# A change to a kernel

A Trainium2 kernel in raw Bass. Each change is traced through the code before it is run; then its result is given, and at the end why.

## The inputs

From the reference program:

~~~python
D_MODEL = 1024
BATCH = 1
SEQ = 512
DEPTH = 2
CHUNK = 64
N_A = DEPTH - DEPTH // 2
N_B = DEPTH // 2
EPS = 1e-6
DN_HEADS = 8
DN_HEAD_DIM = 128
DN_W = DN_HEADS * DN_HEAD_DIM
DN_CONV = 4
SW_Q_HEADS = 16
SW_KV_HEADS = 2
SW_HEAD_DIM = 64
SW_W = SW_Q_HEADS * SW_HEAD_DIM
SW_KV_W = SW_KV_HEADS * SW_HEAD_DIM
WINDOW = 128
WINDOW_CHUNKS = WINDOW // CHUNK
MEM_LEN = 256
MEM_HEADS = 4
MEM_HEAD_DIM = 128
MEM_W = MEM_HEADS * MEM_HEAD_DIM
D_FF = -(-8 * D_MODEL // (3 * 256)) * 256
A_IN = 4 * DN_W + 2 * DN_HEADS + MEM_W
A_OUT = DN_W + MEM_W
B_IN = SW_W + MEM_W
B_OUT = SW_W + MEM_W
kernel_name = 'yoco_gated_deltanet_swa_sink_alibi_memory'
_drawn_inputs = setup_inputs
def setup_inputs(seed: int = 0) -> dict:
    key = jax.random.key(seed)
    ks = iter(jax.random.split(key, 32))
    f32 = jnp.float32
    def nrm(shape, scale):
        return jax.random.normal(next(ks), shape, f32) * scale
    def gain(shape):
        return 1.0 + 0.02 * jax.random.normal(next(ks), shape, f32)
    x = nrm((BATCH, SEQ, D_MODEL), 1.0)
    mem = nrm((BATCH, MEM_LEN, D_MODEL), 1.0)
    a_norm = gain((N_A, D_MODEL))
    a_w_in = nrm((N_A, D_MODEL, A_IN), D_MODEL ** -0.5)
    a_conv = nrm((N_A, DN_CONV, 3 * DN_W), DN_CONV ** -0.5)
    a_A_log = jnp.log(jax.random.uniform(next(ks), (N_A, DN_HEADS), f32, 1.0, 16.0))
    dt = jnp.exp(jax.random.uniform(next(ks), (N_A, DN_HEADS), f32,
                                    math.log(1e-3), math.log(1e-1)))
    a_dt_bias = dt + jnp.log(-jnp.expm1(-dt))
    a_out_norm = gain((N_A, DN_HEAD_DIM))
    a_w_out = nrm((N_A, A_OUT, D_MODEL), A_OUT ** -0.5)
    kv_norm = gain((D_MODEL,))
    w_kv = nrm((D_MODEL, 2 * SW_KV_W), D_MODEL ** -0.5)
    k_norm = gain((SW_HEAD_DIM,))
    b_norm = gain((N_B, D_MODEL))
    b_w_in = nrm((N_B, D_MODEL, B_IN), D_MODEL ** -0.5)
    b_q_norm = gain((N_B, SW_HEAD_DIM))
    b_sinks = nrm((N_B, SW_Q_HEADS), 0.5)
    b_w_out = nrm((N_B, B_OUT, D_MODEL), B_OUT ** -0.5)
    mem_norm = gain((DEPTH, D_MODEL))
    w_mem_kv = nrm((DEPTH, D_MODEL, 2 * MEM_W), D_MODEL ** -0.5)
    mem_q_norm = gain((DEPTH, MEM_HEAD_DIM))
    mem_k_norm = gain((DEPTH, MEM_HEAD_DIM))
    ffn_norm = gain((DEPTH, D_MODEL))
    w_gate_up = nrm((DEPTH, D_MODEL, 2 * D_FF), D_MODEL ** -0.5)
    w_down = nrm((DEPTH, D_FF, D_MODEL), D_FF ** -0.5)
    return dict(x=x, mem=mem, a_norm=a_norm, a_w_in=a_w_in, a_conv=a_conv, a_A_log=a_A_log,
                a_dt_bias=a_dt_bias, a_out_norm=a_out_norm, a_w_out=a_w_out, kv_norm=kv_norm,
                w_kv=w_kv, k_norm=k_norm, b_norm=b_norm, b_w_in=b_w_in, b_q_norm=b_q_norm,
                b_sinks=b_sinks, b_w_out=b_w_out, mem_norm=mem_norm, w_mem_kv=w_mem_kv,
                mem_q_norm=mem_q_norm, mem_k_norm=mem_k_norm, ffn_norm=ffn_norm,
                w_gate_up=w_gate_up, w_down=w_down)
def setup_inputs(seed=0):
    import zlib
    import numpy as np
    out = dict(_drawn_inputs(seed))
    spreads = {}
    factors = {'a_norm': 3.127,
     'a_out_norm': 5.144,
     'kv_norm': 8.0,
     'k_norm': 8.0,
     'b_norm': 8.0,
     'b_q_norm': 8.0,
     'b_sinks': 8.0,
     'mem_norm': 8.0,
     'mem_q_norm': 8.0,
     'mem_k_norm': 8.0,
     'ffn_norm': 2.828}
    for name, (base, spread) in spreads.items():
        noise = np.random.default_rng([zlib.crc32(name.encode()), seed]).standard_normal(out[name].shape)
        drawn = base * np.exp(spread * noise) if base else spread * noise
        out[name] = __import__('jax').numpy.asarray(drawn.astype(out[name].dtype))
    for name, factor in factors.items():
        out[name] = (out[name] * factor).astype(out[name].dtype)
    return out
~~~

## The kernel

This version passes the check below. Parts that the changes do not touch are left out, as marked.

~~~python
import math
from contextlib import ExitStack
import numpy as np
import concourse.bass as bass
from concourse import mybir
F32 = mybir.dt.float32
F32R = mybir.dt.float32r
ALU = mybir.AluOpType
ACT = mybir.ActivationFunctionType
AX = mybir.AxisListType
P = 128
D_MODEL = 1024
SEQ = 512
MEM_LEN = 256
DN_HEADS = 8
DN_W = DN_HEADS * P
MEM_HEADS = 4
MEM_W = MEM_HEADS * P
SW_HEADS = 16
# ... lines 20 to 23 left out
KT = D_MODEL // P
NT = SEQ // P
MT_ = MEM_LEN // P
CAT = (DN_W + MEM_W) // P
# ... lines 28 to 30 left out
QPB = P // SW_DIM
# ... lines 32 to 35 left out
BLOCK0, TILE0 = {}, {}
_b = _n = 0
for _name, _count in _order:
    BLOCK0[_name], TILE0[_name] = _b, _n
# ... lines 40 to 43 left out
OUT_SUB = (CAT // 2, CAT // 2)
# ... lines 45 to 62 left out
(IDENT, ONES, ONES64, TRIU, NEG_LOWER, LEVEL0) = range(6)
# ... lines 64 to 85 left out
(CQ, CK, CV, SZ, QN, KN, TT, ZZ, AT, MM, PM, DD, EG, VB, KBG, KDEC, E0, E1, EC) = range(19)
WS = 19
def yoco_kernel(nc, x, mem, w_stream, w_out, w_down, w_ba, cols_in, squares_in, dist_in, out):
    with ExitStack() as ctx:
# ... lines 90 to 94 left out
        act_hi = sb("act_hi", [P, KT + CAT, SEQ], F32R)
        act_lo = sb("act_lo", [P, KT + CAT, SEQ], F32R)
# ... lines 97 to 100 left out
        kmem = sb("kmem", [P, 2 * MEM_HEADS, MEM_LEN])
# ... lines 102 to 107 left out
        bank = ctx.enter_context(nc.psum_tensor("bank", [P, 8, 512], F32))
        class S:
# ... lines 110 to 118 left out
            block_used = sem("block_used")
# ... lines 120 to 148 left out
            ba_dve = sem("ba_dve")
# ... lines 150 to 154 left out
            c_ready = sem("c_ready")
            sz_done = sem("sz_done")
# ... lines 157 to 159 left out
            rr_done = sem("rr_done")
            qn_done = sem("qn_done")
            kn_done = sem("kn_done")
# ... lines 163 to 167 left out
            gb_done = sem("gb_done")
            eg_done = sem("eg_done")
            dm_pre = sem("dm_pre")
            dm_done = sem("dm_done")
            kb_done = sem("kb_done")
            vtr_done = sem("vtr_done")
# ... lines 174 to 178 left out
            gg_done = sem("gg_done")
            at_done = sem("at_done")
            mt_done = sem("mt_done")
            z_pre = sem("z_pre")
            z_done = sem("z_done")
            t_tr = sem("t_tr")
            t_done = sem("t_done")
# ... lines 186 to 194 left out
            s_done = sem("s_done")
            o_done = sem("o_done")
            osq = sem("osq")
            oss = sem("oss")
            o_ln = sem("o_ln")
            o_rstd = sem("o_rstd")
            o_t1 = sem("o_t1")
            o_t2 = sem("o_t2")
            o_hi = sem("o_hi")
            o_lo = sem("o_lo")
# ... lines 205 to 208 left out
            mq_n = sem("mq_n")
# ... lines 210 to 218 left out
            mq_lo = sem("mq_lo")
# ... lines 220 to 263 left out
        def due(n):
            return not isinstance(n, int) or n > 0
        def at_once(eng):
            eng.wait_ge(S.consts_loaded, 16)
# ... lines 268 to 276 left out
        def w(i):
            return ws[:, i, :]
        def w4(i):
            return ws[:, i, :].rearrange("p (t c) -> p t c", t=NT)
        def sq(i):
            return sq_c[:, i, :]
        def over_tiles(i):
            return sq_c[:, i:i + 1, :].to_broadcast([P, NT, P])
        def col(name, i=0):
            return cols[:, COLS[name] + i:COLS[name] + i + 1]
        def psum(b, n=512):
            return bank[:, b, 0:n]
        def psum4(b):
            return bank[:, b, :].rearrange("p (t c) -> p t c", t=NT)
        def tt(i, t):
            return ws[:, i, t * P:(t + 1) * P]
        result = ws[:, 0:8, :].rearrange("p (t a) c -> p t (a c)", t=NT)
        STORES = ((0, KT // 2), (KT // 2, KT - 1), (KT - 1, KT))
        D = [2, 3, 4, 5, 6, 7]
# ... lines 296 to 299 left out
        BETA, GG, GCUM, GL, EDEC, NBEG, TMP1, TMP2 = range(8)
        def dn(i):
            return dn_s[:, i, :].rearrange("p (h t) -> p h t", h=DN_HEADS)
        def dn_bcast(i, h):
            return dn(i)[:, h, :].unsqueeze(2).to_broadcast([P, NT, P])
# ... lines 305 to 335 left out
        def _(sp):
# ... lines 337 to 379 left out
            for first, end in STORES:
                sp.wait_ge(S.fin_done, end)
                sp.dma_start(out.rearrange("(t p) d -> p t d", p=P)[:, :, first * P:end * P],
                             result[:, :, first * P:end * P]).then_inc(stored, 16)
            sp.wait_ge(stored, 16 * len(STORES))
        @block.gpsimd
        def _(pool):
            def lower(it, c, width):
                pool.wait_ge(S.hi_done, 4 * it + c + 1)
# ... lines 389 to 395 left out
                for j in range(count // 4 * 4, count):
                    lower(0, b0 + j, subtiles(b0 + j))
# ... lines 398 to 404 stand in the diff
                    o_lower(h - 1)
                pool.wait_ge(S.eg_done, h + 1)
                pool.wait_ge(S.qn_done, h + 1)
                nc.gpsimd.tensor_tensor(w(EG), w(EG), w(QN), ALU.mult).then_inc(S.qd_done, 1)
                if following:
                    for j in range(4):
                        lower(h + 1, BLOCK0["dn"] + j + 2, KT)
# ... lines 412 to 416 left out
            turns(pool, DN_HEADS - 1, lambda h: delta(h, True))
            delta(DN_HEADS - 1, False)
            o_lower(DN_HEADS - 1)
            for j in range(2, MEM_HEADS):
                lower(0, BLOCK0["mq0"] + j, KT)
            for name, count in _order[4:]:
# ... lines 423 to 429 stand in the diff
                for k in ks:
                    wsl = slice(k * P, (k + 1) * P)
                    for m, (wt, at) in enumerate(((w_hi, act_hi), (w_hi, act_lo), (w_lo, act_hi))):
# ... lines 433 to 440 stand in the diff
            def transposes4(dst, source):
                for t in range(NT):
                    mm = nc.tensor.transpose(bank[:, dst, t * P:(t + 1) * P], tt(source, t), sq(IDENT))
                return mm
# ... lines 445 to 510 left out
            def key_sums_dn(h):
                pe.wait_ge(S.sq_done, 2 * h + 1)
                nc.tensor.matmul(psum(D[1]), sq(ONES), w(PM), start=True, stop=True).then_inc(S.ss_done, 1)
            def delta(h, fill):
                if h == 0:
                    key_sums_dn(0)
                pe.wait_ge(S.sq_done, 2 * h + 2)
# ... lines 518 to 523 stand in the diff
                if due(h):
                    pe.wait_ge(S.o_ln, h)
                    pe.wait_ge(S.v_done, NT * h)
# ... lines 527 to 537 stand in the diff
                transposes4(D[5], KN).then_inc(S.ktr_done, 1)
                pe.wait_ge(S.kb_done, h + 1)
# ... lines 540 to 559 stand in the diff
                            mm = nc.tensor.matmul(bank[:, D[3 - g], i * P:(i + 1) * P], tt(MM, t), tt(TT, t),
                                                  start=True, stop=True)
                        mm.then_inc(S.p_mm, 1)
                    fill(10 + 2 * k, 11 + 2 * k)
                    for g in range(2):
# ... lines 565 to 568 left out
                        for i, t in enumerate(half_tiles(g)):
                            if k < LEVELS - 1:
                                nc.tensor.matmul(bank[:, D[4 + g], i * P:(i + 1) * P], tt(ZZ, t), tt(PM, t),
                                                 start=True, stop=True)
                            mm = nc.tensor.matmul(bank[:, D[4 + g], (2 + i) * P:(3 + i) * P], tt(PM, t), tt(ZZ, t),
                                                  start=True, stop=True)
                        mm.then_inc(S.tz_mm, 1)
                    fill(11 + 2 * k, 12 + 2 * k)
                pe.wait_ge(S.tz_done, 12 * h + 12)
                pe.wait_ge(S.kbg_done, h + 1)
# ... lines 579 to 585 stand in the diff
                        pe.wait_ge(S.v_done, n)
# ... lines 587 to 593 stand in the diff
                    mm.then_inc(S.v_mm, 1)
                    o_acc = bank[:, D[5], t * P:(t + 1) * P]
# ... lines 596 to 611 stand in the diff
            pe.wait_ge(S.ba_copied, 1)
            for t in range(NT):
                mm = nc.tensor.transpose(bank[:, D[0], t * 16:(t + 1) * 16], ws[0:16, E1, t * P:(t + 1) * P],
                                         sq_c[0:16, IDENT, 0:16])
# ... lines 616 to 630 left out
            def next_heads(h):
                def fill(first, end):
                    for j in range(first // KT, (end - 1) // KT + 1):
                        proj_dn(h + 1, j, range(max(first - KT * j, 0), min(end - KT * j, KT)))
                return fill
            each_head(lambda h: delta(h, next_heads(h)))
            def mem_project(layer, j, ks):
                name = f"mq{layer}"
                if ks[0] == 0:
                    acc_ready(TILE0[name] + j)
                product(0, BLOCK0[name] + j, KT, 0, lambda k: H_AT[layer] + k, psum(j % 2), True, True, ks=ks)
# ... lines 642 to 656 stand in the diff
                    pe.wait_ge(S.mq_sq, u + 1)
                    if due(u):
                        pe.wait_ge(S.mq_ln, u)
                    nc.tensor.matmul(psum(D[0]), sq(ONES), w(2), start=True, stop=True).then_inc(S.mq_ss, 1)
                def scores(j):
                    u = layer * MEM_HEADS + j
                    pe.wait_ge(S.mq_n, u + 1)
                    if due(u):
# ... lines 665 to 671 stand in the diff
                scores(0)
                for j in range(MEM_HEADS):
# ... lines 674 to 678 left out
                    else:
                        if j + 2 == MEM_HEADS:
                            if layer == 0:
                                pe.wait_ge(S.o_lo, DN_HEADS)
# ... lines 683 to 688 left out
                    for m in range(MT_):
                        for t in range(NT):
                            p_t = ws[:, 4:6, :].rearrange("p a c -> p (a c)")[
                                :, t * MEM_LEN + m * P:t * MEM_LEN + (m + 1) * P]
                            mm = nc.tensor.transpose(bank[:, D[4] + m, t * P:(t + 1) * P], p_t, sq(IDENT))
# ... lines 694 to 699 stand in the diff
                    for m in range(MT_):
                        mm = nc.tensor.matmul(psum(D[1]), vmem[:, u, m * P:(m + 1) * P], w(6 + m),
                                              start=(m == 0), stop=(m == MT_ - 1))
# ... lines 703 to 716 stand in the diff
                    if hidden and first:
                        product(i, c + 1, sub[1], sub[0], act_of, psum(j), False, True, ks=range(sub[1] - 1))
                        pe.wait_ge(S.f_lo, hidden)
                        product(i, c + 1, sub[1], sub[0], act_of, psum(j), False, True, ks=range(sub[1] - 1, sub[1]))
                        return
                    product(i, c + 1, sub[1], sub[0], act_of, psum(j), False, True)
# ... lines 723 to 734 left out
            def turn_result(k):
                pe.wait_ge(S.acc_free, TILE0[LAST] + k + 1)
# ... lines 737 to 846 left out
            for u in range(SW_HEADS // QPB):
                following = u + 1 < SW_HEADS // QPB
# ... lines 849 to 863 left out
        def _(act):
            def a(out_, in_, func, **kw):
                return nc.scalar.activation(out_, in_, func, **kw)
            def upper(it, c):
                b = 4 * it + c
                if isinstance(b, int) and b >= N_BLOCKS:
                    return
                width = subtiles(b if isinstance(b, int) else c + 4) * P
                s = c % RING
                act.wait_ge(raw_loaded[s], 16 * it + 16 * (c // RING) + 16)
                if due(b - RING + 1):
                    act.wait_ge(S.block_used, b - RING + 1)
                a(w_hi[:, s, 0:width], w_raw[:, s, 0:width], ACT.Copy).then_inc(S.hi_done, 1)
# ... lines 877 to 909 left out
            def mem_keys(layer):
                for j in range(MEM_HEADS):
# ... lines 912 to 919 left out
                    act.wait_ge(S.acc_free, TILE0[f"mem{layer}"] + 2 * j + 2)
# ... lines 921 to 932 left out
            a(st[:, 8:12], st[:, 2:6], ACT.Ln, scale=1.0 / D_MODEL, bias=col("eps")).then_inc(S.x_ln, 1)
            act.wait_ge(S.x_ln, 1)
            a(st[:, 8:12], st[:, 8:12], ACT.Exp, scale=-0.5).then_inc(S.x_rstd, 1)
            act.wait_ge(S.x_rstd, 1)
            act.wait_ge(S.x_raw_tr, KT)
            for t in range(NT):
                a(rows(0, t), rows(0, t), ACT.Copy, scale=st[:, 8 + t:9 + t]).then_inc(S.x_scaled, 1)
            act.wait_ge(S.ba_loaded, 16)
            a(ba_w[:, 0, :], w(E0)[:, 0:KT * 16], ACT.Copy).then_inc(S.ba_hi, 1)
            mem_keys(1)
            for k in range(KT):
                act.wait_ge(S.x_tr, k + 1)
                a(act_hi[:, k, :], psum(D[k % 4]), ACT.Copy, scale=col("a_norm", k)).then_inc(S.x_evac_hi, 1)
            def conv_tile(h, j):
                c = BLOCK0["dn"] + j
                upper(h, c + 2)
# ... lines 949 to 954 stand in the diff
            ba_ps = bank[:, D[0], 0:NT * 16].rearrange("p (t c) -> p c t", t=NT)
            a(dn(TMP1), ba_ps[:, 0:DN_HEADS, :], ACT.Exp, scale=-1.0).then_inc(S.ba_act, 1)
            a(st[:, 16:24], cols[:, COLS["a_log"]:COLS["a_log"] + DN_HEADS], ACT.Exp).then_inc(S.ba_act, 1)
            act.wait_ge(S.ba_dve, 2)
            a(dn(GL), dn(GL), ACT.Exp, scale=-1.0).then_inc(S.ba_act, 1)
            act.wait_ge(S.ba_act, 3)
            a(dn(GL), dn(GL), ACT.Ln, bias=sq_c[:, ONES, 0:1]).then_inc(S.ba_act, 1)
            conv_tile(0, 0)
            act.wait_ge(S.ba_dve, 7)
            a(dn_s[:, GL, :], bank[:, D[2], 0:32], ACT.Exp).then_inc(S.ba_act, 1)
            a(dn(EDEC), dn(TMP1), ACT.Exp).then_inc(S.ba_act, 1)
            a(dn(TMP2), dn(GCUM), ACT.Exp).then_inc(S.ba_act, 1)
            def silu_qk(h):
                act.wait_ge(S.acc_free, TILE0["dn"] + 4 * h + 2)
                a(ws[:, CQ:CK + 1, :], ws[:, CQ:CK + 1, :], ACT.Silu).then_inc(S.c_ready, 1)
            def silu_v(h):
                act.wait_ge(S.acc_free, TILE0["dn"] + 4 * h + 3)
                a(w(CV), w(CV), ACT.Silu).then_inc(S.c_ready, 1)
            def square_k(h):
                act.wait_ge(S.c_ready, 2 * h + 1)
                if due(h):
                    act.wait_ge(S.tz_mm, 12 * h)
                a(w(PM), w(CK), ACT.Square).then_inc(S.sq_done, 1)
            def square_q(h):
                if due(h):
                    act.wait_ge(S.o_done, h)
                a(w(E0), w(CQ), ACT.Square).then_inc(S.sq_done, 1)
            def rr_k(h):
# ... lines 983 to 1019 stand in the diff
                    square_q(h + 1)
                    rr_k(h + 1)
                act.wait_ge(S.oss, h + 1)
                a(w(E1), psum(D[2]), ACT.Ln, scale=1.0 / P, bias=col("eps")).then_inc(S.o_ln, 1)
                act.wait_ge(S.o_ln, h + 1)
                a(w(E1), w(E1), ACT.Exp, scale=-0.5).then_inc(S.o_rstd, 1)
            conv_tile(0, 1)
            a(act_hi[:, 16:18, :].rearrange("p a (b c) -> p (a b) c", c=P),
              cols[:, COLS["pick"]:COLS["pick"] + DN_HEADS].unsqueeze(2).to_broadcast([P, DN_HEADS, P]),
              ACT.Copy).then_inc(S.pick_done, 1)
            conv_tile(0, 2)
            act.wait_ge(S.rw_mm, 1)
            a(act_hi[:, 18, :], psum(D[3]), ACT.Copy).then_inc(S.rw_hi, 1)
# ... lines 1033 to 1040 left out
            def mem_square(layer, j):
                act.wait_ge(S.acc_free, TILE0[f"mq{layer}"] + j + 1)
                if due(layer * MEM_HEADS + j):
                    act.wait_ge(S.mq_n, layer * MEM_HEADS + j)
# ... lines 1045 to 1052 left out
            def mem_attention(layer):
# ... lines 1054 to 1056 left out
                def rstd_q(j):
                    u = layer * MEM_HEADS + j
                    act.wait_ge(S.mq_ss, u + 1)
                    a(w(2), psum(D[0]), ACT.Ln, scale=1.0 / P, bias=col("eps")).then_inc(S.mq_ln, 1)
                    act.wait_ge(S.mq_ln, u + 1)
                    a(w(2), w(2), ACT.Exp, scale=-0.5, bias=col("ln_q")).then_inc(S.mq_rstd, 1)
# ... lines 1063 to 1066 left out
                for j in range(MEM_HEADS):
# ... lines 1068 to 1073 left out
                    if due(u):
                        act.wait_ge(S.mq_p, u)
                    for t in range(NT):
# ... lines 1077 to 1082 stand in the diff
                    a(w(6), psum(D[4]), ACT.Copy).then_inc(S.mq_pt, 1)
                    if j + 2 < MEM_HEADS:
                        square(j + 2)
                    act.wait_ge(S.mq_o, u + 1)
                    a(act_hi[:, cat_tile(layer, KT + j), :], psum(D[1]), ACT.Copy).then_inc(S.mq_hi, 1)
            mem_attention(0)
            def residual(name, gain, r, last):
# ... lines 1090 to 1097 stand in the diff
                            continue
                        act.wait_ge(S.acc_free, TILE0[name] + k + 1)
                        q = KT * r + k
# ... lines 1101 to 1103 left out
                        at_once(act)
                        nc.scalar.activation(act_hi[:, H_NEXT[name] + k, :], xT[:, k, :], ACT.Copy,
                                             scale=gain(k)).then_inc(S.r_hi, 1)
# ... lines 1107 to 1112 left out
            def result_out(k):
                act.wait_ge(S.fin_tr, k + 1)
                a(result[:, :, k * P:(k + 1) * P], psum4(D[k % 4]), ACT.Copy).then_inc(S.fin_done, 1)
            def rstd(r):
                act.wait_ge(S.r_ss, r + 1)
                a(w(R_T), psum(D[0]), ACT.Ln, scale=1.0 / D_MODEL, bias=col("eps")).then_inc(S.r_ln, 1)
                act.wait_ge(S.r_ln, r + 1)
                a(w(R_T), w(R_T), ACT.Exp, scale=-0.5).then_inc(S.r_done, 1)
            def ffn(layer):
                for half in range(2):
                    c = BLOCK0[f"up{layer}{half}"]
                    def pair(it, j):
# ... lines 1125 to 1127 left out
                        act.wait_ge(S.acc_free, 4 * it + TILE0[f"up{layer}{half}"] + 2 * j + 1)
# ... lines 1129 to 1183 left out
            for u in range(SW_HEADS // QPB):
                following = u + 1 < SW_HEADS // QPB
                if following:
                    sw_rstd_q(u + 1)
                for e in range(QPB):
                    n = 2 * u + e
                    act.wait_ge(S.sw_nm, n + 1)
                    for t in range(NT):
                        a(swp(e)[:, t, SW_DIM:], swp(e)[:, t, SW_DIM:], ACT.Exp,
                          bias=st[:, 36 + 4 * e + t:37 + 4 * e + t], accum_out=st[:, 44 + 4 * e + t:45 + 4 * e + t]).then_inc(S.sw_exp, 1)
                    a(st[:, 52 + 4 * e:56 + 4 * e], st[:, 36 + 4 * e:40 + 4 * e], ACT.Exp,
                      bias=col("sinks", n)).then_inc(S.sw_exp, 1)
# ... lines 1196 to 1212 left out
        def _(dve):
            V = nc.vector
            def mul(out_, x_, y_):
                return V.tensor_tensor(out_, x_, y_, ALU.mult)
            def sub(out_, x_, y_):
                return V.tensor_tensor(out_, x_, y_, ALU.subtract)
            def stt(out_, x_, scalar, y_, op0, op1):
                return V.scalar_tensor_tensor(out=out_, in0=x_, scalar=scalar, in1=y_, op0=op0, op1=op1)
# ... lines 1221 to 1266 left out
            def conv_tile(h, j):
# ... lines 1268 to 1270 left out
                else:
                    dve.wait_ge(S.block_used, 4 * h + BLOCK0["dn"] + 4)
                    if due(h):
                        dve.wait_ge(S.sz_done, h)
                    cp(w(EC), psum(1)).then_inc(S.acc_free, 1)
            def conv_tap(h, j, d):
# ... lines 1277 to 1280 left out
                stt(w(CQ + j)[:, d:], psum(j % 2)[:, 0:SEQ - d], conv_w(h, j, 3 - d), w(CQ + j)[:, d:],
                    ALU.mult, ALU.add).then_inc(S.cv_conv if d < 3 else S.acc_free, 1)
# ... lines 1283 to 1286 left out
            cp(ws[0:16, E1, :], bank[0:16, D[3], :]).then_inc(S.ba_copied, 1)
            dve.wait_ge(S.ba_act, 1)
            V.tensor_tensor(dn(TMP2), ba_ps[:, DN_HEADS:, :], over_t("dt"), ALU.add).then_inc(S.ba_dve, 1)
            dve.wait_ge(S.ba_dve, 1)
            stt(dn(GL), dn(TMP2), -1.0, dn(TMP2), ALU.mult, ALU.max).then_inc(S.ba_dve, 1)
            V.tensor_scalar(dn(TMP1), dn(TMP1), 1.0, None, ALU.add).then_inc(S.ba_dve, 1)
            dve.wait_ge(S.ba_dve, 3)
            V.reciprocal(dn(BETA), dn(TMP1)).then_inc(S.ba_dve, 1)
            dve.wait_ge(S.ba_act, 4)
            stt(dn(TMP2), dn(TMP2), 0.0, dn(GL), ALU.max, ALU.add).then_inc(S.ba_dve, 1)
            dve.wait_ge(S.ba_dve, 5)
            stt(dn(GG), dn(TMP2), -1.0, st[:, 16:24].unsqueeze(2).to_broadcast([P, DN_HEADS, NT]),
                ALU.mult, ALU.mult).then_inc(S.ba_g, 1)
            V.memset(w(KBG), 0.0).then_inc(S.rw_cols, 1)
            dve.wait_ge(S.rw_cols, 1)
            dve.wait_ge(S.ba_g, 1)
            for half, source in enumerate((GG, BETA)):
                for part in range(2):
                    cp(row_cols(half)[:, :, 32 * part:32 * part + DN_HEADS],
                       dn(source).rearrange("p h t -> p t h")).then_inc(S.rw_cols, 1)
            conv_tile(0, 0)
            dve.wait_ge(S.ba_cum, 1)
            cp(dn_s[:, GCUM, :], bank[:, D[1], 0:32]).then_inc(S.ba_dve, 1)
            dve.wait_ge(S.ba_dve, 6)
# ... lines 1311 to 1347 stand in the diff
                        dve.wait_ge(S.p_mm, n + g + 1)
                        own = slice(SEQ // 2 * g, SEQ // 2 * (g + 1))
                        mul(w(PM)[:, own].rearrange("p (t c) -> p t c", c=P),
                            bank[:, D[3 - g], 0:SEQ // 2].rearrange("p (t c) -> p t c", c=P),
                            sq_c[:, LEVEL0 + k:LEVEL0 + k + 1, :].to_broadcast([P, NT // 2, P])).then_inc(S.p_done, 1)
                    for g in range(2):
                        dve.wait_ge(S.tz_mm, n + g + 1)
                        own = slice(SEQ // 2 * g, SEQ // 2 * (g + 1))
                        if k < LEVELS - 1:
                            both = ws[:, TT:ZZ + 1, own]
                            sub(both, both, bank[:, D[4 + g], :].rearrange("p (a c) -> p a c", a=2)
# ... lines 1359 to 1366 stand in the diff
                    dve.wait_ge(S.v_mm, NT * h + t + 1)
                    cp(tt(E0, t), bank[:, D[3], 0:P]).then_inc(S.v_done, 1)
                    if t == NT - 1:
                        break
                    fill(2, t + 1)
                    dve.wait_ge(S.s_mm, 3 * h + t + 1)
                    if t == 0:
                        cp(state[:], bank[:, D[4], 0:P]).then_inc(S.s_done, 1)
                    else:
                        dve.wait_ge(S.s_done, 3 * h + t)
# ... lines 1377 to 1389 stand in the diff
            for half in range(2):
                part = slice(P // 2 * half + 32, P // 2 * (half + 1))
                sub(act_hi[part, 18, :], bank[part, D[3], :], act_hi[part, 18, :].bitcast(F32)).then_inc(S.rw_done, 1)
            conv_tile(0, 3)
            normed_k(0)
            turns(dve, DN_HEADS - 1, lambda h: delta(h, lambda j, d=None: conv_tap(h + 1, j, d) if d else
                                                     conv_tile(h + 1, j)))
            def mem_raw(layer, j):
                dve.wait_ge(S.block_used, BLOCK0[f"mq{layer}"] + j + 1)
# ... lines 1399 to 1404 stand in the diff
            def mem_attention(layer):
                def normed(j):
                    u = layer * MEM_HEADS + j
                    dve.wait_ge(S.mq_rstd, u + 1)
                    if u == 0:
                        dve.wait_ge(S.o_t2, DN_HEADS)
# ... lines 1411 to 1417 stand in the diff
                    u = layer * MEM_HEADS + j
                    dve.wait_ge(S.mq_sc, u + 1)
                    if due(2 * u):
                        dve.wait_ge(S.mq_max, 2 * u)
                    V.tensor_reduce(st[:, 24:28], bank[:, D[2]:D[2] + 2, :].rearrange("p a (b c) -> p (a b) c", b=2),
                                    AX.X, ALU.max).then_inc(S.mq_max, 1)
                    dve.wait_ge(S.mq_max, 2 * u + 1)
                    V.tensor_scalar(st[:, 28:32], st[:, 24:28], -1.0, None, ALU.mult).then_inc(S.mq_max, 1)
# ... lines 1426 to 1428 left out
                    V.reciprocal(st[:, 32:36], st[:, 32:36]).then_inc(S.mq_rcp, 1)
                    dve.wait_ge(S.mq_rcp, u + 1)
                    p4 = ws[:, 4:6, :].rearrange("p a (b c) -> p (a b) c", b=2)
                    mul(p4, p4, st[:, 32:36].unsqueeze(2).to_broadcast([P, NT, MEM_LEN])).then_inc(S.mq_p, 1)
# ... lines 1433 to 1436 left out
                    if j + 2 < MEM_HEADS:
                        mem_raw(layer, j + 2)
# ... lines 1439 to 1445 stand in the diff
                    for j in range(2):
                        k = 2 * i + j
                        dve.wait_ge(S.block_used, 4 * i + BLOCK0[name] + 2 * j + 2)
                        V.tensor_tensor(xT[:, k, :], xT[:, k, :], psum(j), ALU.add
# ... lines 1450 to 1460 left out
                        else:
                            V.tensor_tensor(w(SQ_T), w(SQ_T), w(13 + j), ALU.add).then_inc(S.r_acc, 1)
                        dve.wait_ge(S.r_hi, q + 1)
                        stt(act_lo[:, H_NEXT[name] + k, :], xT[:, k, :], gain(k), hi(H_NEXT[name] + k),
                            ALU.mult, ALU.subtract).then_inc(S.r_lo, 1)
                turns(dve, KT // 2, body)
            def ffn(layer):
                for half in range(2):
                    c = BLOCK0[f"up{layer}{half}"]
                    def pair(it, j):
                        f = HALF * (2 * layer + half) + 2 * it + j
                        dve.wait_ge(S.block_used, 4 * it + c + 2 * j + 1)
# ... lines 1473 to 1475 left out
                        mul(w(j % 2), psum(0), w(R_T)).then_inc(S.acc_free, 1)
                        dve.wait_ge(S.block_used, 4 * it + c + 2 * j + 2)
                        mul(w(4 + j % 2), psum(1), w(R_T)).then_inc(S.acc_free, 1)
                        dve.wait_ge(S.f_silu, f + 1)
                        dve.wait_ge(S.acc_free, 4 * it + TILE0[f"up{layer}{half}"] + 2 * j + 2)
# ... lines 1481 to 1484 left out
                        tile_ = hid_tile(layer, it, j)
# ... lines 1486 to 1627 left out
~~~

## The check

Each version is built for the chip and then run in the instruction-level simulator with its race detector on. The run must end, and the outputs must be finite and agree with the reference within bounds. A version can fail by a data race, a semaphore race, a deadlock, NaN or inf, wrong values, a read of memory that it has not written, or a refusal by the build. The simulator fills memory that was never written with NaN and refuses most reads of bytes that still belong to an earlier tile. The race detector takes semaphore waits and drains, with what follows from them, as order. Queue order serves between TensorE's matmuls and transposes, except in the row-tile case below; on another engine it does not order a compute instruction's write after an earlier compute instruction's read, whatever the distance. It also counts as data races, when nothing orders them, two engines on one PSUM bank and 32-partition quadrant, reads included; two matmuls from different row tiles of one tiling mode into one bank and quadrant; and two Pool instructions in which different Q7 cores both read or both write the same 16 partitions, the cores being counted from each operand's start partition. A wait on an engine's compute instruction covers its earlier compute instructions. Most reads of SBUF or PSUM bytes last written under another tensor's name are refused, padding included.

## Change 1, to the kernel above

~~~diff
--- before.py
+++ after.py
@@ -398,7 +398,7 @@
             def o_lower(h):
                 at_once(pool)
                 pool.wait_ge(S.o_hi, h + 1)
-                nc.gpsimd.tensor_tensor(act_lo[:, h + KT, :], w(MM), act_hi[:, h + KT, :].bitcast(F32),
+                nc.gpsimd.tensor_tensor(act_lo[:, h + KT, :], w(SZ), act_hi[:, h + KT, :].bitcast(F32),
                                         ALU.subtract).then_inc(S.o_lo, 1)
             def delta(h, following):
                 if due(h):
@@ -423,7 +423,7 @@
                 lower_all(name, count)
         @block.tensor
         def _(pe):
-            def product(it, c, nsub, k0, act0, acc, start, stop, n=SEQ, off=0, ks=None):
+            def product(it, c, nsub, k0, act0, acc, start, stop, n=SEQ, off=0, ks=None, used=1):
                 ks = range(nsub) if ks is None else ks
                 if ks[0] == 0:
                     pe.wait_ge(S.lo_done, 4 * it + c + 1)
@@ -433,8 +433,8 @@
                         mm = nc.tensor.matmul(acc, wt[:, c % RING, wsl], at[:, act0(k0 + k), off:off + n],
                                               start=(start and k == 0 and m == 0),
                                               stop=(stop and k == nsub - 1 and m == 2))
-                if ks[-1] == nsub - 1:
-                    mm.then_inc(S.block_used, 1)
+                if ks[-1] == nsub - 1 and used:
+                    mm.then_inc(S.block_used, used)
             def acc_ready(n):
                 if due(n - 1):
                     pe.wait_ge(S.acc_free, n - 1)
@@ -518,6 +518,10 @@
                 if due(h):
                     pe.wait_ge(S.at_done, h)
                 nc.tensor.matmul(psum(D[0]), sq(ONES), w(E0), start=True, stop=True).then_inc(S.ss_done, 1)
+                pe.wait_ge(S.c_ready, 2 * h + 2)
+                if due(3 * h):
+                    pe.wait_ge(S.s_done, 3 * h)
+                transposes4(D[4], CV).then_inc(S.vtr_done, 1)
                 if h == 0:
                     pe.wait_ge(S.rw_done, 2)
                     pe.wait_ge(S.pick_done, 1)
@@ -527,11 +531,7 @@
                 for half in range(2):
                     nc.tensor.matmul(psum(D[2 + half]), pick(h, half), rows(half), start=True, stop=True
                                      ).then_inc(S.gb_done, 1)
-                pe.wait_ge(S.c_ready, 2 * h + 2)
-                if due(3 * h):
-                    pe.wait_ge(S.s_done, 3 * h)
-                transposes4(D[4], CV).then_inc(S.vtr_done, 1)
-                fill(0, 4)
+                fill(0, 2)
                 pe.wait_ge(S.kn_done, h + 1)
                 if due(h):
                     pe.wait_ge(S.o_t1, h)
@@ -540,20 +540,20 @@
                 for t in range(NT):
                     mm = nc.tensor.matmul(bank[:, D[1], t * P:(t + 1) * P], tt(KN, t), tt(PM, t), start=True, stop=True)
                 mm.then_inc(S.gg_done, 1)
+                fill(2, 9)
+                pe.wait_ge(S.z_done, h + 1)
+                pe.wait_ge(S.dm_pre, h + 1)
+                transposes4(D[2], ZZ).then_inc(S.t_tr, 1)
                 pe.wait_ge(S.qn_done, h + 1)
                 for t in range(NT):
                     mm = nc.tensor.matmul(bank[:, D[0], t * P:(t + 1) * P], tt(KN, t), tt(QN, t), start=True, stop=True)
                 mm.then_inc(S.gg_done, 1)
-                fill(4, 10)
-                pe.wait_ge(S.z_done, h + 1)
-                pe.wait_ge(S.dm_pre, 2 * h + 1)
-                transposes4(D[2], ZZ).then_inc(S.t_tr, 1)
-                fill(10, 12)
+                fill(9, 12)
                 for k in range(1, LEVELS):
                     n = 12 * h + 2 * (k - 1)
                     for g in range(2):
                         if k == 1:
-                            pe.wait_ge(S.t_done, h + 1)
+                            pe.wait_ge(S.t_done, 2 * h + 2)
                         else:
                             pe.wait_ge(S.tz_done, n + g - 1)
                         for i, t in enumerate(half_tiles(g)):
@@ -579,7 +579,6 @@
                 for t in range(NT):
                     mm = nc.tensor.matmul(bank[:, D[2], t * P:(t + 1) * P], tt(KBG, t), tt(ZZ, t), start=True, stop=True)
                 mm.then_inc(S.nw_mm, 1)
-                pe.wait_ge(S.at_done, h + 1)
                 for t in range(NT):
                     n = NT * h + t
                     if due(n):
@@ -587,7 +586,10 @@
                     v_acc = bank[:, D[3], 0:P]
                     mm = nc.tensor.matmul(v_acc, tt(ZZ, t), tt(VB, t), start=True, stop=(t == 0))
                     if t:
-                        fill(23 + 2 * t, 24 + 2 * t)
+                        if t < NT - 1:
+                            fill(23 + 2 * t, 24 + 2 * t)
+                        elif h + 1 < DN_HEADS:
+                            key_sums_dn(h + 1)
                         pe.wait_ge(S.nw_done, h + 1)
                         pe.wait_ge(S.s_done, 3 * h + t)
                         mm = nc.tensor.matmul(v_acc, tt(MM, t), state[:], start=False, stop=True)
@@ -596,16 +598,15 @@
                     pe.wait_ge(S.qd_done, h + 1)
                     if t:
                         nc.tensor.matmul(o_acc, state[:], tt(EG, t), start=True, stop=False)
-                    fill(24 + 2 * t, 25 + 2 * t)
+                    fill(min(24 + 2 * t, 29), min(25 + 2 * t, 30))
                     pe.wait_ge(S.v_done, n + 1)
                     if t < NT - 1:
                         nc.tensor.matmul(bank[:, D[4], 0:P], tt(KDEC, t), ws[:, E0, t * P:(t + 1) * P],
                                          start=True, stop=True).then_inc(S.s_mm, 1)
+                    pe.wait_ge(S.at_done, h + 1)
                     mm = nc.tensor.matmul(o_acc, ws[:, E0, t * P:(t + 1) * P], tt(AT, t), start=(t == 0), stop=True)
                 mm.then_inc(S.o_done, 1)
-                fill(31, 32)
-                if h + 1 < DN_HEADS:
-                    key_sums_dn(h + 1)
+                fill(30, 32)
                 pe.wait_ge(S.osq, h + 1)
                 nc.tensor.matmul(psum(D[2]), sq(ONES), w(E1), start=True, stop=True).then_inc(S.oss, 1)
             proj_dn(0, 0)
@@ -642,15 +643,20 @@
             def out_ahead(layer, j):
                 name = f"out{layer}"
                 act_of = (lambda k: cat_tile(layer, k))
-                if j == 0:
-                    acc_ready(TILE0[name])
-                    product(0, BLOCK0[name], OUT_SUB[0], 0, act_of, psum(0), True, False)
+                def first_part(tile_):
+                    acc_ready(TILE0[name] + tile_)
+                    product(0, BLOCK0[name] + 2 * tile_, OUT_SUB[0], 0, act_of, psum(tile_), True, False,
+                            used=1 - tile_)
+                    product(0, BLOCK0[name] + 2 * tile_ + 1, OUT_SUB[1], OUT_SUB[0], act_of, psum(tile_), False, True,
+                            ks=range(0, KT - OUT_SUB[0]))
+                def second_part(tile_):
+                    pe.wait_ge(S.mq_lo, MEM_HEADS * layer + MEM_HEADS - 1)
+                    product(0, BLOCK0[name] + 2 * tile_ + 1, OUT_SUB[1], OUT_SUB[0], act_of, psum(tile_), False, True,
+                            ks=range(KT - OUT_SUB[0], OUT_SUB[1] - 1))
+                if j < 2:
+                    first_part(j)
                 else:
-                    product(0, BLOCK0[name] + 1, OUT_SUB[1], OUT_SUB[0], act_of, psum(0), False, True,
-                            ks=range(0, KT - OUT_SUB[0]))
-                    pe.wait_ge(S.mq_lo, MEM_HEADS * layer + MEM_HEADS - 1)
-                    product(0, BLOCK0[name] + 1, OUT_SUB[1], OUT_SUB[0], act_of, psum(0), False, True,
-                            ks=range(KT - OUT_SUB[0], OUT_SUB[1] - 1))
+                    second_part(j - 2)
             def mem_attention(layer):
                 def sums(j):
                     u = layer * MEM_HEADS + j
@@ -665,7 +671,7 @@
                         pe.wait_ge(S.mq_p, u)
                     for t in range(NT):
                         mm = nc.tensor.matmul(bank[:, D[2] + t // 2, (t % 2) * MEM_LEN:(t % 2 + 1) * MEM_LEN],
-                                              tt(3, t), kmem[:, u, :], start=True, stop=True)
+                                              tt(EG, t), kmem[:, u, :], start=True, stop=True)
                     mm.then_inc(S.mq_sc, 1)
                 sums(0)
                 mem_project(layer, 1, range(KT // 2 if layer else 0, KT))
@@ -694,6 +700,8 @@
                     mm.then_inc(S.mq_tr, 1)
                     if j + 2 < MEM_HEADS:
                         mem_project(layer, j + 2, range(7, KT))
+                    elif j + 1 == MEM_HEADS:
+                        out_ahead(layer, 2)
                     pe.wait_ge(S.mq_pt, 2 * u + 2)
                     if due(u):
                         pe.wait_ge(S.mq_lo, u)
@@ -703,14 +711,17 @@
                     mm.then_inc(S.mq_o, 1)
                     if j + 1 < MEM_HEADS:
                         scores(j + 1)
+                    else:
+                        out_ahead(layer, 3)
             delta(DN_HEADS - 1, lambda first, end: mem_project(0, 0, range(first, min(end, KT))) if first < KT else None)
             mem_attention(0)
             def out_tiles(name, layer, sub, act_of, ahead=False, hidden=None):
                 def tile(i, j):
                     c = BLOCK0[name] + 2 * j
                     first = isinstance(i, int) and (i, j) == (0, 0)
-                    if ahead and first:
-                        product(i, c + 1, sub[1], sub[0], act_of, psum(j), False, True, ks=range(sub[1] - 1, sub[1]))
+                    if ahead and isinstance(i, int) and i == 0:
+                        product(i, c + 1, sub[1], sub[0], act_of, psum(j), False, True, ks=range(sub[1] - 1, sub[1]),
+                                used=1 + j)
                         return
                     acc_ready(TILE0[name] + 2 * i + j)
                     product(i, c, sub[0], 0, act_of, psum(j), True, False)
@@ -949,6 +960,8 @@
                 if j < 3:
                     at_once(act)
                     act.wait_ge(S.block_used, 4 * h + c + 1)
+                    if j == 0 and due(h):
+                        act.wait_ge(S.qn_done, h)
                     nc.scalar.activation(w(CQ + j), psum(j % 2), ACT.Copy,
                                          scale=conv_w(h, j, 3)).then_inc(S.cv_tap, 1)
             act.wait_ge(S.ba_mm, 1)
@@ -983,37 +996,44 @@
                 act.wait_ge(S.ss_done, 2 * h + 1)
                 a(w(PM), psum(D[1]), ACT.Ln, bias=col("eps")).then_inc(S.rr_ln, 1)
                 act.wait_ge(S.rr_ln, 2 * h + 1)
-                a(w(PM), w(PM), ACT.Exp, scale=-0.5).then_inc(S.rr_done, 1)
+                a(psum(D[1]), w(PM), ACT.Exp, scale=-0.5).then_inc(S.rr_done, 1)
             def o_upper(h):
                 at_once(act)
                 act.wait_ge(S.o_t2, h + 1)
-                a(act_hi[:, h + KT, :], w(MM), ACT.Copy).then_inc(S.o_hi, 1)
+                a(act_hi[:, h + KT, :], w(SZ), ACT.Copy).then_inc(S.o_hi, 1)
             def delta(h, fill, following):
+                act.wait_ge(S.gb_done, 2 * h + 1)
+                a(w(EG), psum(D[2]), ACT.Exp).then_inc(S.eg_done, 1)
                 act.wait_ge(S.ss_done, 2 * h + 2)
                 a(w(E0), psum(D[0]), ACT.Ln, bias=col("eps")).then_inc(S.rr_ln, 1)
+                at_once(act)
+                act.wait_ge(S.dm_pre, h + 1)
+                for t in range(NT):
+                    nc.scalar.activation(tt(DD, t), tt(DD, t), ACT.Exp, bias=dn(TMP1)[:, h, t:t + 1]
+                                         ).then_inc(S.dm_done, 1)
                 act.wait_ge(S.rr_ln, 2 * h + 2)
-                a(w(E0), w(E0), ACT.Exp, scale=-0.5, bias=col("ln_q")).then_inc(S.rr_done, 1)
-                act.wait_ge(S.gb_done, 2 * h + 1)
-                a(w(EG), psum(D[2]), ACT.Exp).then_inc(S.eg_done, 1)
-                if due(h):
-                    o_upper(h - 1)
-                act.wait_ge(S.dm_pre, 2 * h + 2)
-                a(w(DD), w(DD), ACT.Exp).then_inc(S.dm_done, 1)
+                a(psum(D[0]), w(E0), ACT.Exp, scale=-0.5, bias=col("ln_q")).then_inc(S.rr_done, 1)
+                act.wait_ge(S.z_pre, h + 1)
+                a(w(MM), psum(D[1]), ACT.Copy).then_inc(S.t_done, 1)
                 fill(0)
                 act.wait_ge(S.t_tr, h + 1)
                 a(w(TT), psum(D[2]), ACT.Copy).then_inc(S.t_done, 1)
+                if due(h):
+                    o_upper(h - 1)
                 fill(1)
-                if following:
-                    silu_qk(h + 1)
                 act.wait_ge(S.acc_free, TILE0["dn"] + 4 * h + 4)
+                if due(h):
+                    act.wait_ge(S.o_lo, h)
                 a(w(SZ), w(EC), ACT.Silu).then_inc(S.sz_done, 1)
                 fill(2)
                 if following:
+                    silu_qk(h + 1)
+                if following:
+                    square_k(h + 1)
+                fill(3)
+                if following:
                     silu_v(h + 1)
                 act.preload_act_table_set("natural_log_exp_and_others")
-                fill(3)
-                if following:
-                    square_k(h + 1)
                 act.wait_ge(S.o_done, h + 1)
                 a(w(E1), psum(D[5]), ACT.Square).then_inc(S.osq, 1)
                 if following:
@@ -1077,6 +1097,11 @@
                         a(mq_p_of(t), bank[:, D[2] + t // 2, (t % 2) * MEM_LEN:(t % 2 + 1) * MEM_LEN], ACT.Exp, bias=st[:, 28 + t:29 + t], accum_out=st[:, 32 + t:33 + t]).then_inc(S.mq_exp, 1)
                     if j + 2 < MEM_HEADS:
                         upper(0, c + j + 4)
+                    elif j + 1 < MEM_HEADS:
+                        upper(0, c + j + 4)
+                        upper(0, c + j + 5)
+                    else:
+                        upper(0, c + j + 5)
                     act.wait_ge(S.mq_tr, u + 1)
                     if due(u):
                         act.wait_ge(S.mq_o, u)
@@ -1090,8 +1115,12 @@
                 def body(i):
                     for j in range(2):
                         k = 2 * i + j
-                        upper(i, BLOCK0[name] + 2 * j + 2)
-                        upper(i, BLOCK0[name] + 2 * j + 3)
+                        if name.startswith("out") and isinstance(i, int) and i == 0:
+                            if j == 1:
+                                upper(i, BLOCK0[name] + 5)
+                        else:
+                            upper(i, BLOCK0[name] + 2 * j + 2)
+                            upper(i, BLOCK0[name] + 2 * j + 3)
                         if name == LAST and k > 0:
                             result_out(k - 1)
                         if last:
@@ -1311,37 +1340,38 @@
             sub(dn_s[:, TMP1, :], bank[:, D[2], 0:32], dn_s[:, GCUM, :]).then_inc(S.ba_dve, 1)
             dve.wait_ge(S.ba_act, 7)
             stt(dn(NBEG), dn(BETA), -1.0, dn(TMP2), ALU.mult, ALU.mult).then_inc(S.ba_dve, 1)
-            dve.wait_ge(S.ba_dve, 8)
+            V.tensor_scalar(dn(TMP1), dn(GCUM), -1.0, None, ALU.mult).then_inc(S.ba_dve, 1)
+            dve.wait_ge(S.ba_dve, 9)
             def normed_k(h):
                 dve.wait_ge(S.rr_done, 2 * h + 1)
-                mul(w(KN), w(CK), w(PM)).then_inc(S.kn_done, 1)
+                mul(w(KN), w(CK), psum(D[1])).then_inc(S.kn_done, 1)
+            def o_finish(h):
+                dve.wait_ge(S.o_rstd, h + 1)
+                dve.wait_ge(S.o_t1, h + 1)
+                mul(w(SZ), w(SZ), w(E1)).then_inc(S.o_t2, 1)
             def delta(h, fill, following=True):
-                dve.wait_ge(S.rr_done, 2 * h + 2)
-                mul(w(QN), w(CQ), w(E0)).then_inc(S.qn_done, 1)
                 dve.wait_ge(S.gb_done, 2 * h + 2)
                 dve.wait_ge(S.kn_done, h + 1)
                 mul(w(PM), w(KN), psum(D[3])).then_inc(S.kb_done, 1)
                 dve.wait_ge(S.eg_done, h + 1)
                 V.tensor_tensor(w4(DD), psum4(D[2]), over_tiles(NEG_LOWER), ALU.add).then_inc(S.dm_pre, 1)
-                dve.wait_ge(S.dm_pre, 2 * h + 1)
-                sub(w4(DD), w4(DD), dn_bcast(GCUM, h)).then_inc(S.dm_pre, 1)
+                if due(h):
+                    o_finish(h - 1)
                 dve.wait_ge(S.vtr_done, h + 1)
                 mul(w4(VB), psum4(D[4]), dn_bcast(BETA, h)).then_inc(S.vb_done, 1)
-                dve.wait_ge(S.dm_done, h + 1)
+                dve.wait_ge(S.dm_done, NT * h + NT)
                 dve.wait_ge(S.gg_done, 2 * h + 1)
-                if due(h):
-                    dve.wait_ge(S.o_lo, h)
-                mul(w(MM), psum(D[1]), w(DD)).then_inc(S.mt_done, 1)
+                mul(psum(D[1]), psum(D[1]), w(DD)).then_inc(S.mt_done, 1)
                 dve.wait_ge(S.mt_done, h + 1)
-                mul(w4(ZZ), w4(MM), over_tiles(LEVEL0)).then_inc(S.z_pre, 1)
+                mul(psum4(D[3]), psum4(D[1]), over_tiles(LEVEL0)).then_inc(S.z_pre, 1)
                 dve.wait_ge(S.z_pre, h + 1)
-                sub(w4(ZZ), over_tiles(IDENT), w4(ZZ)).then_inc(S.z_done, 1)
-                dve.wait_ge(S.gg_done, 2 * h + 2)
-                mul(w(AT), psum(D[0]), w(DD)).then_inc(S.at_done, 1)
+                sub(w4(ZZ), over_tiles(IDENT), psum4(D[3])).then_inc(S.z_done, 1)
+                dve.wait_ge(S.rr_done, 2 * h + 2)
+                mul(w(QN), w(CQ), psum(D[0])).then_inc(S.qn_done, 1)
                 dve.wait_ge(S.ktr_done, h + 1)
                 mul(w4(KBG), psum4(D[5]), dn_bcast(NBEG, h)).then_inc(S.kbg_done, 1)
                 mul(w4(KDEC), psum4(D[5]), dn_bcast(EDEC, h)).then_inc(S.kdec_done, 1)
-                fill(0)
+                fill(0, 1)
                 for k in range(1, LEVELS):
                     n = 12 * h + 2 * (k - 1)
                     for g in range(2):
@@ -1359,8 +1389,12 @@
                                 ).then_inc(S.tz_done, 1)
                         else:
                             sub(w(ZZ)[:, own], w(ZZ)[:, own], bank[:, D[4 + g], SEQ // 2:]).then_inc(S.tz_done, 1)
-                    if k >= 4:
-                        fill(1, k - 3)
+                    if k <= 2:
+                        fill(0, k + 1)
+                    elif k <= 5:
+                        fill(1, k - 2)
+                dve.wait_ge(S.gg_done, 2 * h + 2)
+                mul(w(AT), psum(D[0]), w(DD)).then_inc(S.at_done, 1)
                 dve.wait_ge(S.nw_mm, h + 1)
                 cp(w(MM), psum(D[2])).then_inc(S.nw_done, 1)
                 for t in range(NT):
@@ -1377,13 +1411,11 @@
                         stt(state[:], state[:], dn(GL)[:, h, t:t + 1], bank[:, D[4], 0:P], ALU.mult, ALU.add
                             ).then_inc(S.s_done, 1)
                 fill(3)
+                dve.wait_ge(S.osq, h + 1)
+                dve.wait_ge(S.sz_done, h + 1)
+                stt(w(SZ), psum(D[5]), col("out_norm"), w(SZ), ALU.mult, ALU.mult).then_inc(S.o_t1, 1)
                 if following:
                     normed_k(h + 1)
-                dve.wait_ge(S.o_rstd, h + 1)
-                mul(w(E1), psum(D[5]), w(E1)).then_inc(S.o_t1, 1)
-                dve.wait_ge(S.o_t1, h + 1)
-                dve.wait_ge(S.sz_done, h + 1)
-                stt(w(MM), w(E1), col("out_norm"), w(SZ), ALU.mult, ALU.mult).then_inc(S.o_t2, 1)
             conv_tile(0, 1)
             conv_tile(0, 2)
             dve.wait_ge(S.rw_hi, 1)
@@ -1399,6 +1431,8 @@
                 if due(layer * MEM_HEADS + j - 1):
                     dve.wait_ge(S.mq_n, layer * MEM_HEADS + j - 1)
                 if layer == 0:
+                    if j == 0:
+                        dve.wait_ge(S.qn_done, DN_HEADS)
                     cp(w(j % 2), psum(j % 2)).then_inc(S.acc_free, 1)
                 else:
                     mul(w(j % 2), psum(j % 2), w(R_T)).then_inc(S.acc_free, 1)
@@ -1411,7 +1445,7 @@
                     if due(u):
                         dve.wait_ge(S.mq_sc, u)
                     dve.wait_ge(S.acc_free, TILE0[f"mq{layer}"] + j + 1)
-                    stt(w(3), w(j % 2), col(f"mq{layer}"), w(2), ALU.mult, ALU.mult).then_inc(S.mq_n, 1)
+                    stt(w(EG), w(j % 2), col(f"mq{layer}"), w(2), ALU.mult, ALU.mult).then_inc(S.mq_n, 1)
                 normed(0)
                 mem_raw(layer, 1)
                 for j in range(MEM_HEADS):
@@ -1439,7 +1473,8 @@
                     dve.wait_ge(S.mq_hi, u + 1)
                     tile_ = cat_tile(layer, KT + j)
                     sub(act_lo[:, tile_, :], psum(D[1]), hi(tile_)).then_inc(S.mq_lo, 1)
-            delta(DN_HEADS - 1, lambda j, d=None: mem_raw(0, 0) if j == 0 else None, False)
+            delta(DN_HEADS - 1, lambda j, d=None: mem_raw(0, 0) if (j, d) == (0, 1) else None, False)
+            o_finish(DN_HEADS - 1)
             mem_attention(0)
             def residual(name, gain, r, last):
                 def body(i):
~~~

### Trace

1. Hunks in order.
- Pool `o_lower`: source MM becomes SZ.
- PE `product`: new `used`, the step on `block_used`.
- PE `delta`: CV transposes (bank D[4]) move ahead of the gate rows; fills are re-cut; the ZZ transposes precede the second `gg_done`; `t_done` wait is `2h+2`, `dm_pre` wait is `h+1`; the `at_done` wait moves into the t loop; `key_sums_dn(h+1)` moves to t=3.
- PE `out_ahead`: split into first and second parts for tiles 0 and 1. `scores` reads EG. `out_tiles` finishes both tiles of i=0 with `used=1 + j`.
- ACT: `qn_done` wait in `conv_tile`; Exp results go to PSUM D[1] and D[0]; DD Exp per tile with bias TMP1; MM copied from D[1]; `o_upper`, silu and square reordered; extra `upper` calls.
- DVE: TMP1 = -GCUM; `o_finish`; M and Z steps in PSUM; AT after the level loop; conv taps moved; mem uses EG.

2. TMP1. Who last reads the old TMP1? ACT's `a(dn(EDEC), dn(TMP1), ACT.Exp)` is the sixth `ba_act`; DVE waits 7 before overwriting. `ba_dve` counts 6 for GCUM, 7 for TMP1, 8 for NBEG, 9 for the negation, matching `wait_ge(S.ba_dve, 9)`. The value `exp(D[2] + NEG_LOWER - gcum)` is unchanged, since the bias is per partition and per tile t.

3. DD. DVE writes it once per head, `dm_pre` h+1. ACT waits `dm_pre >= h+1` and increments `dm_done` four times; DVE waits `NT*h+NT`: 4, 20 at h=4, 32 at h=7. AT now reads DD late; does the next head overwrite it unordered? The next DD write follows `gb_done 2h+4`, and PE had passed `at_done, h+1` first. Ordered.

4. Bank D[1] (3). PE key sum; ACT Ln reads after `ss_done`; ACT Exp writes; DVE `normed_k` reads after `rr_done`; PE writes gg after `kn_done` and `kb_done`; DVE multiplies in place after `gg_done`, then reads for `z_pre` after `mt_done`; ACT copies to MM after `z_pre`. The next key sum waits `sq_done 2h+3`, an ACT increment issued after that copy, and ACT had waited for `z_pre`. No two engines meet there. Each DVE op has at most one PSUM input: `psum4(D[3])` out, `psum4(D[1])` and `over_tiles` in. All writes are fp32, which the Trainium skill's PSUM page permits for both engines.

5. Bank D[3]. PE gate row, read for `kb_done`; DVE writes `z_pre`, reads it for `z_done`. PE's level-1 product into D[3] follows its `z_done` wait. D[2]: DVE adds after `eg_done`, PE transposes after `dm_pre h+1`, ACT copies TT, and PE waits `t_done 2h+2`, which also covers the MM copy. D[0]: PE, ACT Ln, ACT Exp, DVE `qn_done`, PE gg, DVE AT; the next head's `ss_done` product waits `at_done, h`. Each handover carries a wait.

6. MM and SZ. ACT's MM write must follow PE's reads of the old MM in `tt(MM, t), state[:]`; ACT has waited `gb_done 2h+1`, a later PE instruction. DVE's later MM write waits `nw_mm`. SZ: `o_t1` waits `osq` and `sz_done`; `o_finish` waits `o_rstd` and `o_t1`; ACT reads after `o_t2`, Pool after `o_hi`, and the new Silu waits `o_lo, h`. E1: Square at head h follows ACT's `o_t2, h`, so the DVE read is finished. These close.

7. Can the head loop deadlock? ACT order in delta(h): EG, Ln, DD, Exp to D[0], MM, conv 0, TT, `o_upper(h-1)`, conv 1, SZ, conv 2, `silu_qk`, `square_k`, conv 3, `silu_v`, `osq`.
- conv 0 waits `qn_done h+1`; DVE reaches it with only earlier ACT results, and PE's `gg_done 2h+1` comes before fill(2, 9).
- Pool is held at `o_lower(h-1)` until after TT; PE needs blocks of tile 2 only at index 16 (k=3), and tiles 0 and 1 were lowered one head earlier (`j + 2`, j=2,3).
- DVE fill(1,1) at k=3 needs ACT conv 1, hence index 15, issued by PE at k=2 after `tz_mm`. DVE frees tile 0 at k=2, before PE's index 16.
- `silu_qk` needs tile 1 freed at k=5; `square_k` needs `tz_mm 12h+12`; PE's t=3 key sum needs only that. `silu_v` needs DVE's t=2 fill.
No cycle.

8. Fill coverage: 0-2, 2-9, 9-12, 12..23 in levels, then t=0: 24; t=1: 25, 26; t=2: 27, 28; t=3: 29; then 30-32. Complete and unrepeated. At h=7 the lambda gives 0,1 then 2..7. DVE's `(0, 1)` call occurs once, as `fill(0, 1)`, and `mem_raw(0,0)` overwrites CQ after `qn_done 8`.

9. CQ, CK, CV. Moved `conv_tile` j=0 writes CQ; DVE's read closes through the new `qn_done` wait. ACT's own square read of CQ closes through `ss_done`. CV's PE read precedes the `block_used` that conv 2 waits on. PM: `square_k` waits `tz_mm 12h+12`; `rr_k` follows `ss_done`.

10. out blocks. The `raw_loaded` formula with `s = c % RING` and one load per slot per `it` of four blocks implies RING 4. Let b0 be out's first block. mem j=0..1 upper b0, b1; j=2: b2 needs `block_used` out-1, b3 needs out (mq tile 3, PE at j=1); j=3: b4 needs out+1, given by first_part(0). That is PE's j=2 if the left-out call passes `j + 2 - MEM_HEADS`, as the old branches suggest. Counts: +1 for b0, 0 for b2, +1 for b1, +2 for b2 and b3: total 4. DVE waits out+2 and out+4, both met after the right product. `upper` b5 needs out+2: met. Accumulator: tile 1 waits `acc_free` TILE0, i.e. mq tile 3 freed, bank 1.

11. Subtiles: OUT_SUB (6, 6). First part: tiles 0-5, then k 0,1 (6, 7); second part k 2..4 (heads 0-2) after `mq_lo` 3; last k=5. Correct. Tiles 6 and 7 are read one call earlier than before; in layer 0 `o_lo, DN_HEADS` covers them. The layer-1 wait is left out.

12. EG as mem query. Layer 0: PE's EG reads finish before `mq_ss`, so before `mq_rstd`. PE's `scores` waits `mq_n`. Layer 1: whether slot 12 coincides with R_T or a live attention slot is in left-out lines; nothing printed shows it.

13. Weighing. No printed line yields a race, cycle or wrong count. The riskiest new access is the PSUM work on D[1] and D[3] shared by three engines; `act.wait_ge(S.z_pre, h + 1)` and `pe.wait_ge(S.t_done, 2 * h + 2)` close it. What remains is layer 1's unseen wait and slot 12. The forecast is that the version will pass.

Verdict before the run: it passes the check (chance of passing: 77 in 100).

### Result

The version passed the check. It also gave the right result on a Trainium2 chip.

## Why change 1 passed

A near version failed with a data race:

~~~text
PsumBankConflict: PSUM bank conflict (core 0): Activation READ(bank) and the earlier DVE READ(bank) both use PSUM bank 3, partitions 0-31, and nothing orders them: the earlier instruction is DVE instruction #99 and engine Activation is only synchronized with DVE instructions through #98.
Prior Instruction I-11539 : DVE TensorTensor wait:S[mt_done]>=1 out=[dt.float32@bank_set+2560:[[4096, 128], [1, 512]]] in=[dt.float32@bank_set+1536:[[4096, 128], [1, 512]], dt.float32@sq_c_set+640:[[1536, 128], [0, 4], [1, 128]]] op=AluOpType.mult  update:S[z_pre]++1
[cut]
~~~

From that version to this one:

~~~diff
--- before.py
+++ after.py
@@ -961,4 +961,6 @@
                     at_once(act)
                     act.wait_ge(S.block_used, 4 * h + c + 1)
+                    if j == 0 and due(h):
+                        act.wait_ge(S.qn_done, h)
                     nc.scalar.activation(w(CQ + j), psum(j % 2), ACT.Copy,
                                          scale=conv_w(h, j, 3)).then_inc(S.cv_tap, 1)
@@ -1012,5 +1014,5 @@
                 act.wait_ge(S.rr_ln, 2 * h + 2)
                 a(psum(D[0]), w(E0), ACT.Exp, scale=-0.5, bias=col("ln_q")).then_inc(S.rr_done, 1)
-                act.wait_ge(S.mt_done, h + 1)
+                act.wait_ge(S.z_pre, h + 1)
                 a(w(MM), psum(D[1]), ACT.Copy).then_inc(S.t_done, 1)
                 fill(0)
@@ -1410,5 +1412,5 @@
                             ).then_inc(S.s_done, 1)
                 fill(3)
-                dve.wait_ge(S.o_done, h + 1)
+                dve.wait_ge(S.osq, h + 1)
                 dve.wait_ge(S.sz_done, h + 1)
                 stt(w(SZ), psum(D[5]), col("out_norm"), w(SZ), ALU.mult, ALU.mult).then_inc(S.o_t1, 1)
@@ -1430,4 +1432,6 @@
                     dve.wait_ge(S.mq_n, layer * MEM_HEADS + j - 1)
                 if layer == 0:
+                    if j == 0:
+                        dve.wait_ge(S.qn_done, DN_HEADS)
                     cp(w(j % 2), psum(j % 2)).then_inc(S.acc_free, 1)
                 else:
~~~

The change keeps M in PSUM bank D[1], which is bank 3 since `D = [2, 3, 4, 5, 6, 7]`. DVE multiplies there in place and signals `mt_done`. Two readers then want the bank: DVE's `mul(psum4(D[3]), psum4(D[1]), over_tiles(LEVEL0))` and ACT's `a(w(MM), psum(D[1]), ACT.Copy)`. In the passing version ACT first waits `act.wait_ge(S.z_pre, h + 1)`, the increment of that very DVE read, so the two reads cannot overlap.

The near version had `act.wait_ge(S.mt_done, h + 1)`. That covers the data ACT copies, but not DVE's following read. The message names that DVE instruction: it waits `mt_done>=1`, reads `bank_set+1536` (bank 1536/512 = 3), writes `bank_set+2560` (bank 5, D[3]) and updates `z_pre`. It says Activation is synchronized only through DVE #98, one short of #99. The ACT side is only "READ(bank)"; the MM copy fits it, since it reads bank 3 and in the near version waited on `mt_done`, the increment of the DVE multiply just before #99.

The deciding rule comes from the check and the message: two engines on one bank and 32-partition quadrant conflict, reads included. The Trainium skill's PSUM page agrees: on trn2, reads colliding with reads raise `PSUM_COLLISION` and mostly return wrong data. The near version on a chip: not run.

The trace in hindsight. The forecast was right. Steps 4 and 13 decided it: step 4 follows bank 3 through PE, ACT and DVE and notes "ACT copies to MM after `z_pre`", and step 13 names the `z_pre` wait as one of two closing lines; the near version waited on `mt_done` there. The other three waits that differ, `qn_done` twice and `osq`, guard pairs that the message does not name. Recounted: `ba_dve` reaches 9, `dm_done` 32 at h=7, `block_used` 1+0+1+2 = 4 over the four out blocks.

Step 10 guessed RING and the left-out `out_ahead` call; steps 11 and 12 left layer 1's wait and slot 12 open. The pass and the right chip result show no fault there, without showing the unseen lines.

To carry over. When a change moves an intermediate into a PSUM bank that two engines then read in one 32-partition quadrant, check that something orders the second reader after the first reader, such as a wait on the first reader's own increment or on that of a later compute instruction of its engine, not merely a wait on the producer's.
